# A change to a kernel

A Trainium2 kernel in Tile for eight cores. Each change is traced through the code before it is run; then its result is given, and at the end why.

## The inputs

From the reference program:

~~~python
D_MODEL = 2048
BATCH = 1
SEQ = 512
DEPTH = 1
D_MIX = D_MODEL
ROPE_THETA = 10000.0
RMS_EPS = 1e-6
NEG_INF = -1e30
TINY = 1e-30
Q_BLOCK = 128
WIDTH_A = D_MIX // 2
HEAD_DIM_A = 128
N_HEADS_A = WIDTH_A // HEAD_DIM_A
N_KV_A = 2
GROUP_A = N_HEADS_A // N_KV_A
KV_A = N_KV_A * HEAD_DIM_A
CMP_BLOCK = 32
CMP_STRIDE = 16
CMP_HIDDEN = 256
SEL_BLOCK = 64
SEL_TOPK = 16
SEL_Q_CHUNK = 32
WIN_A = 512
FORCE_SCORE = 1e4
WIDTH_B = D_MIX - WIDTH_A
HEAD_DIM_B = 64
N_HEADS_B = WIDTH_B // HEAD_DIM_B
N_KV_B = 2
GROUP_B = N_HEADS_B // N_KV_B
KV_B = N_KV_B * HEAD_DIM_B
WIN_B = 128
IN_SIZES = (WIDTH_A, KV_A, KV_A, KV_A, KV_A, KV_A, KV_A, WIDTH_A, 3 * N_HEADS_A,
            WIDTH_B, KV_B, KV_B, WIDTH_B)
D_IN = 2 * WIDTH_A + 6 * KV_A + 3 * N_HEADS_A + 2 * WIDTH_B + 2 * KV_B
kernel_name = 'nsa_swa_sink_hybrid_block'
_drawn_inputs = setup_float32
def setup_float32(seed: int = 0) -> dict:
    key = jax.random.key(0)
    ks = jax.random.split(key, 12)
    def nrm(k, shape, scale):
        return jax.random.normal(k, shape, jnp.float32) * scale
    flat_in = CMP_BLOCK * HEAD_DIM_A
    return {
        'x': nrm(ks[0], (BATCH, SEQ, D_MODEL), 1.0),
        'w_in': nrm(ks[1], (DEPTH, D_MODEL, D_IN), D_MODEL ** -0.5),
        'cmp_k_w1': nrm(ks[2], (DEPTH, flat_in, CMP_HIDDEN), flat_in ** -0.5),
        'cmp_k_w2': nrm(ks[3], (DEPTH, CMP_HIDDEN, HEAD_DIM_A), CMP_HIDDEN ** -0.5),
        'cmp_v_w1': nrm(ks[4], (DEPTH, flat_in, CMP_HIDDEN), flat_in ** -0.5),
        'cmp_v_w2': nrm(ks[5], (DEPTH, CMP_HIDDEN, HEAD_DIM_A), CMP_HIDDEN ** -0.5),
        'cmp_k_pos': nrm(ks[6], (DEPTH, CMP_BLOCK, HEAD_DIM_A), 0.1),
        'cmp_v_pos': nrm(ks[7], (DEPTH, CMP_BLOCK, HEAD_DIM_A), 0.1),
        'sinks': nrm(ks[8], (DEPTH, N_HEADS_B), 1.0),
        'w_out': nrm(ks[9], (DEPTH, D_MIX, D_MODEL), D_MIX ** -0.5),
        'norm_g': 1.0 + nrm(ks[10], (DEPTH, D_MODEL), 0.01),
        'final_g': 1.0 + nrm(ks[11], (D_MODEL,), 0.01),
    }
def setup_float32(seed=0):
    import zlib
    import numpy as np
    out = dict(_drawn_inputs(seed))
    spreads = {}
    factors = {'cmp_k_w1': 2.782,
     'cmp_k_w2': 2.803,
     'cmp_k_pos': 8.0,
     'cmp_v_pos': 12.824,
     'sinks': 36.586,
     'norm_g': 8.0,
     'final_g': 33.758}
    for name, (base, spread) in spreads.items():
        noise = np.random.default_rng([zlib.crc32(name.encode()), seed]).standard_normal(out[name].shape)
        drawn = base * np.exp(spread * noise) if base else spread * noise
        out[name] = __import__('jax').numpy.asarray(drawn.astype(out[name].dtype))
    for name, factor in factors.items():
        out[name] = (out[name] * factor).astype(out[name].dtype)
    return out
def setup_inputs():
    return {k: jnp.asarray(v).astype(jnp.bfloat16) for k, v in setup_float32(0).items()}
~~~

## The kernel

This version passes the check below.

~~~python
import contextlib
import numpy as np
import concourse.bass as bass
from concourse import mybir
from concourse.libnrt import PhysicalAddress, get_dma_mask_from_physical, logical_to_physical_core_id
bf = mybir.dt.bfloat16
fh = mybir.dt.float16
f32 = mybir.dt.float32
AF = mybir.ActivationFunctionType
OP = mybir.AluOpType
AX = mybir.AxisListType
RG = [list(range(8))]
NEG = -1e30
def input_shard_spec():
    a = ("core_a", "core_b", "hbm")
    return {
        "cmp_k_w1": (None, a, None),
        "cmp_v_w1": (None, a, None),
        "cmp_k_pos": (None, a, None),
        "cmp_v_pos": (None, a, None),
        "sinks": (None, ("core_a", "core_b")),
        "w_out": (None, None, a),
        "final_g": (a,),
    }
def _tables():
    import ml_dtypes
    tok = np.stack([np.r_[np.arange(0, 128), np.arange(384, 512)],
                    np.r_[np.arange(128, 256), np.arange(256, 384)]])
    inv128 = 10000.0 ** (-np.arange(0, 128, 2) / 128)
    inv64 = 10000.0 ** (-np.arange(0, 64, 2) / 64)
    a128 = np.concatenate([inv128, inv128])[:, None]
    a64 = np.concatenate([inv64] * 4)[:, None]
    tq = np.zeros((2, 128, 4, 256), np.float32)
    for th in range(2):
        t = tok[th][None, :]
        tq[th, :, 0] = np.cos(a128 * t)
        tq[th, :, 1] = np.sin(a128 * t) * np.where(np.arange(128) < 64, 1, -1)[:, None]
        tq[th, :, 2] = np.cos(a64 * t)
        tq[th, :, 3] = np.sin(a64 * t)
    ab = np.zeros((8, 128, 2), np.float32)
    ab[:, :, 0] = 1.0
    ab[2:4, :, 0] = 0.0
    ab[2:4, :, 1] = 1.0
    tkb = np.zeros((8, 128, 2, 2, 32), np.float32)
    tkb[:, :, 0] = 1.0
    for th in range(2):
        for s in range(2):
            t = tok[th][s * 128:(s + 1) * 128][:, None]
            tkb[6 + th, :, 0, s] = np.cos(t * inv64[None])
            tkb[6 + th, :, 1, s] = np.sin(t * inv64[None])
    q, k = np.arange(128)[:, None], np.arange(128)[None]
    tu = np.concatenate([np.where(k <= q, 0, NEG), np.where(k > q, 0, NEG)], 1)
    cm = np.zeros((2, 128, 66), np.float32)
    for th in range(2):
        for s in range(2):
            c = np.arange(32)[None]
            ok = (c * 16 + 31 <= tok[th][s * 128:(s + 1) * 128][:, None]) & (c < 31)
            cm[th, :, s * 32:(s + 1) * 32] = np.where(ok, 0, NEG)
            cm[th, :, 64 + s] = ok.any(1)
    p64 = np.zeros((128, 128), np.float32)
    for m in range(128):
        if m % 64 < 32:
            p64[m + 32, m] = -1
        else:
            p64[m - 32, m] = 1
    cb = p64.astype(np.float16)
    b16 = ml_dtypes.bfloat16
    return (tq.reshape(2, 128, 1024).astype(np.float16), ab, tkb.reshape(8, 128, 128).astype(np.float16), tu.astype(b16), cm.astype(b16), cb)
def kernel(tc, ins, outs):
    nc = tc.nc
    out = outs[0][0].rearrange("(n p) d -> n p d", p=128)
    x = ins["x"][0]
    w_in = ins["w_in"][0]
    tq_d, ab_d, tkb_d, tu_d, cm_d, cb_d = [nc.inline_tensor(a, name="ct%d" % n) for n, a in enumerate(_tables())]
    sp, pe, dve, act, pool = nc.sync, nc.tensor, nc.vector, nc.scalar, nc.gpsimd
    vpid = dve.partition_id()
    vg = vpid // 4
    vth = vpid % 2
    ppid = pe.partition_id()
    pth = ppid % 2
    qpid = pool.partition_id()
    qth = qpid % 2
    Dep, Cls, Rsn = mybir.DependencyInfo, mybir.DependencyClass, mybir.DependencyReason
    def nosync(a, b):
        return
    def after(a, b):
        tc.add_manual_dep(a.ins, b.ins.name, Dep(Cls.Sync, Rsn.DATA), reason="gate")
    ET = mybir.EngineType
    with tc.sbuf_pool(name="sb", bufs=1) as sb, tc.sbuf_pool(name="wk", bufs=2) as wk, \
            tc.psum_pool(name="ps", bufs=2) as ps, contextlib.ExitStack() as stack, \
            tc.manual_schedule(engines={ET.PE, ET.DVE, ET.Activation, ET.SP, ET.Pool}):
        def mm_bank(shape, dt=f32):
            return ps.tile(shape, dt, name="mm", tag="mm", bufs=2)
        def ss_bank(shape, dt=f32):
            return ps.tile(shape, dt, name="ss", tag="ss", bufs=2)
        def tt_bank():
            return ps.tile([128, 8, 128], fh, name="tt", tag="tt", bufs=2)
        def tt32_bank(shape):
            return ps.tile(shape, f32, name="tt32", tag="tt", bufs=2)
        cexp = sb.tile([128, 2], f32, name="cexp")
        dve.memset(cexp[:], -0.5)
        ep = sb.tile([128, 2, 8], f32, name="ep")
        dve.memset(ep[:], 1e-6 / 8)
        ep2 = sb.tile([128, 16], f32, name="ep2")
        dve.memset(ep2[:], 1e-6 / 16)
        junk = sb.tile([128, 8], f32, name="junk")
        idt = sb.tile([128, 128], fh, name="idt")
        pm = sb.tile([128, 128], fh, name="pm")
        idh, pm64 = idt[:], pm[:]
        act.activation(junk[:, 0:2], cexp[:], AF.Abs_reciprocal_sqrt)
        gr = sb.tile([16, 128], bf, name="gr")
        gr2 = sb.tile([8, 128], bf, name="gr2")
        pool.dma_start(out=gr[:], in_=ins["norm_g"][0].rearrange("(k p) -> k p", p=128))
        pool.memset(idh, 0.0)
        pool.affine_select(out=idh, in_=idh, compare_op=OP.not_equal, fill=1.0, base=0, pattern=[[-1, 128]], channel_multiplier=1)
        pool.dma_start(out=gr2[0:4], in_=ins["cmp_k_pos"][0])
        pool.dma_start(out=gr2[4:8], in_=ins["cmp_v_pos"][0])
        xt = sb.tile([128, 2, 2048], bf, name="xt", tag="xt", bufs=1)
        xrow = x.rearrange("(n p) d -> n p d", p=128)
        w4 = w_in.rearrange("(k p) n -> p k n", p=128)
        wkk = sb.tile([128, 16, 256], bf, name="wkk", tag="w", bufs=4)
        for arm in tc.SwitchCoreId([ET.SP], n=128):
            par = arm.logical % 2
            rk = arm.logical % 8
            ck = rk // 2 * 256 + rk // 6 * 256 + 1024
            for c in range(0, 2048, 512):
                sp.dma_start(out=xt[:, 0, c:c + 512], in_=xrow[par, :, c:c + 512])
            sp.dma_start(out=xt[:, 1, 0:1024], in_=xrow[3 - par, :, 0:1024])
            sp.dma_start(out=wkk[:, 0:4], in_=w4[:, 0:4, ck:ck + 256])
            sp.dma_start(out=xt[:, 1, 1024:2048], in_=xrow[3 - par, :, 1024:2048])
            for k in range(4, 16, 4):
                sp.dma_start(out=wkk[:, k:k + 4], in_=w4[:, k:k + 4, ck:ck + 256])
        pid = sp.partition_id()
        ci = pid // 2
        th = pid % 2
        def load_w(name, col, parts=1, gate=None, tag="w", bufs=4):
            t = sb.tile([128, 16, 256], bf, name=name, tag=tag, bufs=bufs)
            n = 16 // parts
            for q in range(parts):
                load_part(t, col, q * n, (q + 1) * n, gate if q == 0 else None)
            return t
        def load_part(t, col, k0, k1, gate):
            d = sp.dma_start(out=t[:, k0:k1], in_=w4[:, k0:k1, bass.ds(col, 256)])
            if gate is not None:
                after(d, gate)
        i2 = pid // 4
        i3 = pid // 6
        tq = sb.tile([128, 4, 256], fh, name="tq")
        tqv = tq_d.rearrange("v p f -> p v f")[:, bass.ds(th, 1), :].rearrange("p v (a b) -> p (v a) b", a=4)
        sp.dma_start(out=tq[:, 0:2], in_=tqv[:, 0:2])
        ab = sb.tile([128, 2], f32, name="ab")
        sp.dma_start(out=ab[:], in_=ab_d.rearrange("v p f -> p v f")[:, bass.ds(pid, 1), :].rearrange("p v f -> p (v f)"))
        cv = ci * 512 + i2 * 652 + i3 * 652 + 1792
        wv = load_w("wv", cv, 4)
        tkb = sb.tile([128, 2, 2, 32], fh, name="tkb")
        sp.dma_start(out=tkb[:], in_=tkb_d.rearrange("v p f -> p v f")[:, bass.ds(pid, 1), :].rearrange("p v (a b c) -> p (v a) b c", a=2, b=2))
        tu = sb.tile([128, 256], bf, name="tu")
        sp.dma_start(out=tu[:], in_=tu_d[:, :])
        wqa = load_w("wqa", ci * 256, 2)
        w1 = sb.tile([128, 2, 4, 256], bf, name="w1")
        vr = sb.tile([128, 8, 2, 128], fh, name="vr")
        kr = sb.tile([128, 8, 256], fh, name="kr")
        hr = sb.tile([128, 8, 128], fh, name="hr")
        yr = [sb.tile([128, 8, 256], bf, name="yr%d" % s) for s in range(2)]
        yb = [sb.tile([128, 8, 256], bf, name="yb%d" % s) for s in range(2)]
        er = [sb.tile([128, 8, 130], f32, name="er%d" % t) for t in range(4)]
        cc = stack.enter_context(tc.collective(replica_groups=RG, shared_outs=[t[:] for t in (kr, vr, hr, *yr, *yb, *er)], sems=11))
        nsem = iter(cc.sems)
        def exchange(dst_ap, src_ap, dst, a2a=False):
            sem = next(nsem)
            if a2a:
                n = cc.remote_dma_broadcast_einops(dst_ap, src_ap, remote_sem=sem, rearrange="R p S f -> S p R f")
            else:
                n = cc.remote_dma_broadcast_einops(dst_ap, src_ap, remote_sem=sem, repeat="R p f -> S p R f")
            cc.wait_inc(sem, n, acquire=[dst[:]])
        wz_ = sb.tile([128, 512], fh, name="wz_")
        dve.memset(wz_[:], 0)
        KB = sb.tile([128, 2, 4, 128], fh, name="KB")
        VB = sb.tile([128, 2, 2, 2, 128], fh, name="VB")
        Pc = sb.tile([128, 4, 128], fh, name="Pc")
        hsv = sb.tile([128, 2, 128], fh, name="hsv")
        KC = sb.tile([128, 2, 2, 33, 4], fh, name="KC")
        mkA = sb.tile([128, 8, 256], fh, name="mkA")
        mkB = sb.tile([128, 8, 256], fh, name="mkB")
        mk = sb.tile([128, 6, 128], bf, name="mk")
        mk1 = sb.tile([128, 4, 128], bf, name="mk1")
        mk0 = sb.tile([128, 3, 256], bf, name="mk0")
        pool.memset(mkA[:, :, 128:256], 0)
        ones = sb.tile([128, 128], fh, name="ones")
        dve.memset(ones[:], 16.0)
        wrm = ps.tile([128, 512], f32, name="oA", tag="oA", bufs=1)
        def warm(n):
            for _ in range(n):
                pe.matmul(wrm[:], wz_[:, 0:128], wz_[:], start=True, stop=True)
        pe.matmul(wrm[:, 0:128], wz_[:, 0:128], wz_[:, bass.ds(pth * 128, 128)], start=True, stop=True)
        warm(1)
        ssq = sb.tile([128, 2, 8], f32, name="ssq")
        rst = sb.tile([128, 2], f32, name="rst")
        hT = sb.tile([128, 16, 2, 128], fh, name="hT")
        hR = sb.tile([128, 16, 2, 128], fh, name="hR")
        rB = sb.tile([128, 2, 128], fh, name="rB")
        gf = sb.tile([128, 16], f32, name="gf")
        pg = ss_bank([128, 16])
        def jn():
            return wk.tile([128, 512], bf, name="jn", bufs=3)
        def msq(s):
            ms = mss[s] = wk.tile([128, 1], f32, name="ms")
            dve.scalar_tensor_tensor(junk[:, 0:8], ssq[:, s], 1.0 / 2048, ep[:, 0], OP.mult, OP.add, accum_out=ms[:])
        def rsq(s):
            act.activation(rst[:, s:s + 1], mss[s][:], AF.Abs_reciprocal_sqrt)
        mss = {}
        def diag(s, eng):
            dg = wk.tile([128, 128], fh, name="dg")
            eng.tensor_scalar(dg[:], idh, rst[:, s:s + 1], None, OP.mult)
            dgs.append(dg)
        dgs = []
        dve.tensor_copy(junk[:, 2:4], wz_[:, bass.ds(vpid // 6, 2)])
        dve.tensor_copy(junk[:, 2:4], wz_[:, bass.ds(vg + vpid % 4, 2)])
        pool.tensor_copy(junk[:, 4:6], wz_[:, bass.ds(qth, 2)])
        pR = ps.tile([128, 3, 128], f32, name="pR", tag="oB", bufs=1)
        def spread(s, eng):
            pe.matmul(pR[:, s], ones[:], dgs[s][:], start=True, stop=True)
            eng(rB[:, s], pR[:, s])
        def norm(s, q, eng):
            eng.tensor_tensor(hT[:, 4 * q:4 * q + 4, s], hR[:, 4 * q:4 * q + 4, s], rB[:, s:s + 1].to_broadcast([128, 4, 128]), OP.mult)
        def sqd(s, a, b, j):
            dve.scalar_tensor_tensor(jn()[:, 0:b - a], xt[:, s, a:b], 1.0, xt[:, s, a:b], OP.mult, OP.mult, accum_out=ssq[:, s, j:j + 1])
        def sqa(s, a, b, j):
            act.activation(jn()[:, 0:b - a], xt[:, s, a:b], AF.Square, accum_out=ssq[:, s, j:j + 1])
        dve.memset(ssq[:], 0)
        sqp = wk.tile([128, 2, 512], bf, name="tz", bufs=2)
        pT = {}
        def tgroup(s, q):
            p = pT[s, q] = ((ss_bank, mm_bank, tt32_bank, tt32_bank), (ss_bank, mm_bank, ss_bank, tt32_bank))[s][q]([128, 4, 128])
            for k in range(4):
                kk = q * 4 + k
                pe.matmul(p[:, k], xt[:, s, kk * 128:(kk + 1) * 128], idh, start=True, stop=True)
        def evac(s, q, on_dve, parts=1, mid=None):
            p = pT[s, q]
            if on_dve:
                n = 4 // parts
                for a in range(0, 4, n):
                    dve.tensor_tensor(hR[:, q * 4 + a:q * 4 + a + n, s], p[:, a:a + n], gf[:, q * 4 + a:q * 4 + a + n].unsqueeze(2).to_broadcast([128, n, 128]), OP.mult)
            else:
                for k in range(4):
                    kk = q * 4 + k
                    if k == 2 and mid:
                        mid()
                    act.activation(hR[:, kk, s], p[:, k], AF.Copy, scale=gf[:, kk:kk + 1])
        def kpart(k0, k1):
            for k in range(k0, k1):
                for c in range(2):
                    pe.matmul(pk[:, c], wkk[:, k, c * 128:(c + 1) * 128], hR[:, k].rearrange("p s t -> p (s t)"), start=False, stop=(k == 15 and c == 1))
        tgroup(0, 0)
        pe.matmul(pg[:], gr[:], idh[0:16, 0:16], start=True, stop=True)
        tgroup(0, 1)
        tgroup(0, 2)
        tgroup(0, 3)
        for q in range(4):
            sqd(0, q * 512, q * 512 + 256, 2 * q)
            sqa(0, q * 512 + 256, q * 512 + 512, 2 * q + 1)
            if q == 1:
                dve.tensor_scalar(gf[:], pg[:], 1.0 / 16, None, OP.mult)
        evac(0, 0, True, 2)
        msq(0)
        evac(0, 1, False, 1, lambda: rsq(0))
        for c in range(2):
            pool.tensor_tensor(sqp[:, c], xt[:, 1, c * 512:c * 512 + 512], xt[:, 1, c * 512:c * 512 + 512], OP.mult)
        tgroup(1, 0)
        tgroup(1, 1)
        evac(1, 0, True, 2)
        diag(0, dve)
        evac(0, 2, True)
        evac(1, 1, False)
        pk = ps.tile([128, 2, 256], f32, name="pk", tag="oA", bufs=1)
        for st in range(2):
            for k in range(4):
                for c in range(2):
                    pe.matmul(pk[:, c, st * 128:st * 128 + 128], wkk[:, k, c * 128:(c + 1) * 128], hR[:, k, st], start=(k == 0 and c == 0 and st == 0), stop=False)
        spread(0, act.copy)
        tgroup(1, 2)
        tgroup(1, 3)
        pe.matmul(pR[:, 2, 0:8], gr2[:], idh[0:8, 0:8], start=True, stop=True)
        evac(0, 3, False)
        evac(1, 2, True)
        evac(1, 3, True)
        for q in range(3):
            norm(0, q, pool)
        for c in range(2):
            dve.tensor_scalar(jn()[:], sqp[:, c], 1.0, 0.0, OP.mult, OP.add, accum_out=ssq[:, 1, c:c + 1])
        sqd(1, 1024, 1536, 2)
        sqa(1, 1536, 2048, 3)
        kpart(4, 8)
        kpart(8, 12)
        msq(1)
        rsq(1)
        norm(0, 3, dve)
        diag(1, dve)
        tk = sb.tile([128, 2, 256], fh, name="tk")
        dve.tensor_scalar(tk[:, 0], tq[:, 0], ab[:, 0:1], ab[:, 1:2], OP.mult, OP.add)
        dve.tensor_scalar(tk[:, 1], tq[:, 1], ab[:, 0:1], None, OP.mult)
        kpart(12, 14)
        spread(1, act.copy)
        kpart(14, 16)
        norm(1, 0, dve)
        norm(1, 3, pool)
        pool.memset(KB[:], 0)
        pool.memset(VB[:], 0)
        pool.memset(Pc[:], 0)
        pool.memset(hsv[:], 0)
        def masks():
            pool.memset(mk[:, 1], NEG)
            pool.memset(mk[:, 2], 0)
            pool.memset(mk1[:], 0)
            pool.tensor_copy(mk[:, 0], tu[:, 0:128])
            pool.tensor_copy(mk[:, 3], tu[:, 0:128])
            pool.tensor_copy(mk[:, 4], tu[:, 128:256])
            pool.tensor_copy(mk[:, 5], tu[:, 0:128])
            mkf = mk[:].rearrange("p a b -> p (a b)")
            pool.tensor_copy(mk1[:, 1], mkf[:, bass.ds(qth * 128, 128)])
            pool.tensor_copy(mk1[:, 3], mkf[:, bass.ds(qth * 128 + 256, 128)])
            pool.tensor_copy(mk0[:, 0], mkf[:, bass.ds(qth * 256, 256)])
            pool.tensor_copy(mk0[:, 1], mkf[:, bass.ds(qth * 512, 256)])
            pool.tensor_copy(mk0[:, 2], mkf[:, bass.ds(qth * 128 + 384, 256)])
        def unit_chunk(p, w, c, k0, k1, last=None):
            m = None
            for k in range(k0, k1):
                m = pe.matmul(p[:, c], w[:, k, c * 128:(c + 1) * 128], hT[:, k].rearrange("p s t -> p (s t)"), start=(k == 0), stop=(k == 15))
                if k == 0 and last is not None:
                    nosync(m, last)
            return m
        def unit(w):
            p = mm_bank([128, 2, 256])
            unit_chunk(p, w, 1, 0, 16, unit_chunk(p, w, 0, 0, 16))
            return p
        def rope_raw(p, scale):
            raw = wk.tile([128, 512], fh, name="raw")
            act.activation(raw[:], p[:].rearrange("p c t -> p (c t)"), AF.Copy, scale=scale)
            return raw
        def rope_mul(raw, cos, sin):
            rv = raw[:].rearrange("p (c t) -> p c t", c=2)
            t1 = wk.tile([128, 2, 256], fh, name="t1")
            t2 = wk.tile([128, 2, 256], fh, name="t2")
            dve.tensor_tensor(t1[:], rv, cos.unsqueeze(1).to_broadcast([128, 2, 256]), OP.mult)
            dve.tensor_tensor(t2[:], rv, sin.unsqueeze(1).to_broadcast([128, 2, 256]), OP.mult)
            return t1, t2
        def rope_dve(p, cos, sin, dst):
            raw = wk.tile([128, 512], fh, name="raw")
            rv = raw[:].rearrange("p (c t) -> p c t", c=2)
            dve.tensor_tensor(rv, p[:], rB[:].rearrange("p s t -> p (s t)").unsqueeze(1).to_broadcast([128, 2, 256]), OP.mult)
            norm(1, 1, dve)
            norm(1, 2, dve)
            t1 = wk.tile([128, 2, 256], fh, name="t1")
            t2 = wk.tile([128, 2, 256], fh, name="t2")
            dve.tensor_tensor(t1[:], rv, cos.unsqueeze(1).to_broadcast([128, 2, 256]), OP.mult)
            for a, b in ((0, 64), (64, 0)):
                dve.tensor_tensor(t2[a:a + 64], rv[b:b + 64], sin[b:b + 64].unsqueeze(1).to_broadcast([64, 2, 256]), OP.mult)
            return dve.tensor_tensor(dst[:], t1[:], t2[:], OP.add)
        def rope_rot(t, pm, dst):
            pr = ss_bank([128, 512])
            pe.matmul(pr[:], idh, t[0][:].rearrange("p c t -> p (c t)"), start=True, stop=False)
            pe.matmul(pr[:], pm, t[1][:].rearrange("p c t -> p (c t)"), start=False, stop=True)
            return act.copy(dst[:].rearrange("p c t -> p (c t)"), pr[:])
        mineV = sb.tile([128, 2, 4, 2, 128], fh, name="mineV")
        mineK = sb.tile([128, 2, 256], fh, name="mineK")
        rope_dve(pk, tk[:, 0], tk[:, 1], mineK)
        for d in range(2):
            gK = act.copy(mkA[:, 4 * d:4 * d + 4, 0:128].rearrange("p j (b l) -> p j b l", l=4), mineK[:].rearrange("p c t -> p (c t)").rearrange("p (b j l) -> p j b l", j=4, l=4))
        dve.tensor_copy(mkB[:].rearrange("p (g j) t -> p g j t", g=2), mineK[:].unsqueeze(2).to_broadcast([128, 2, 4, 256]))
        act.activation(junk[:, 0:2], ep[:, 0, 0:2], AF.Tanh)
        pv = mm_bank([128, 2, 256])
        def vpart(k0, k1):
            for s in range(2):
                for k in range(k0, k1):
                    pe.matmul(pv[:, s], hT[:, k, s], wv[:, k], start=(k == 0 and s == 0), stop=(k == 15 and s == 1))
        vpart(0, 8)
        vpart(8, 16)
        semK = next(nsem)
        for arm in tc.SwitchCoreId([ET.Pool], n=256):
            nK = cc.remote_dma_broadcast_einops(kr[:], (mkB if arm.logical % 8 > 3 else mkA)[:], remote_sem=semK, rearrange="R p S f -> S p R f")
        cc.wait_inc(semK, nK, acquire=[kr[:]])
        wqb = sb.tile([128, 16, 256], bf, name="wqb", tag="w", bufs=4)
        for q in range(4):
            load_part(wqb, ci * 256 + 3608, 4 * q, 4 * q + 4, gK if q == 1 else None)
        sp.dma_start(out=w1[:, 0], in_=ins["cmp_k_w1"][0].rearrange("(l d) h -> d l h", d=128))
        masks()
        pv4 = pv[:].rearrange("p s (b d) -> p s b d", d=64)
        pvc = pv[:, :, 0:128].rearrange("p s (c d) -> p s c d", d=32)
        mvf = mineV[:, :, 0].rearrange("p g s (a d) -> p s g a d", d=64)
        tc_ = sb.tile([128, 2, 4, 32], f32, name="tc_")
        ts_ = sb.tile([128, 2, 4, 32], f32, name="ts_")
        rb = sb.tile([128, 2, 6, 32], fh, name="rb")
        dve.tensor_tensor(tc_[:], pvc, tkb[:, 0].unsqueeze(2).to_broadcast([128, 2, 4, 32]), OP.mult)
        dve.tensor_tensor(ts_[:], pvc, tkb[:, 1].unsqueeze(2).to_broadcast([128, 2, 4, 32]), OP.mult)
        act.copy(mvf[:, :, 1, 1], pv4[:, :, 3])
        act.copy(rb[:, :, 4:6].rearrange("p s c d -> p s (c d)"), pv4[:, :, 2])
        vf = vpid // 6
        rbf = rb[:].rearrange("p s c d -> p s (c d)")
        dve.tensor_tensor(rb[:, :, 0:4:2], tc_[:, :, 0:4:2], ts_[:, :, 1:4:2], OP.subtract)
        dve.tensor_tensor(rb[:, :, 1:4:2], tc_[:, :, 1:4:2], ts_[:, :, 0:4:2], OP.add)
        act.copy(mvf[:, :, 0, 0], rb[:, :, 0:2].rearrange("p s c d -> p s (c d)"))
        dve.tensor_copy(mvf[:, :, 0, 1], rbf[:, :, bass.ds(vf * 64 + 64, 64)])
        dve.tensor_copy(mvf[:, :, 1, 0], rbf[:, :, bass.ds(128 - vf * 64, 64)])
        mv8 = mineV[:].rearrange("p g j s f -> p g j (s f)")
        gV = dve.tensor_copy(mv8[:, :, 1:4], mv8[:, :, 0:1].to_broadcast([128, 2, 3, 256]))
        exchange(vr[:].rearrange("p r s f -> p r (s f)"), mv8.rearrange("p g j f -> p (g j) f"), vr, True)
        d = sp.dma_start(out=w1[:, 1], in_=ins["cmp_v_w1"][0].rearrange("(l d) h -> d l h", d=128))
        after(d, gV)
        for t in range(4):
            pool.memset(er[t][:], 0)
        sp.dma_start(out=tq[:, 2:4], in_=tqv[:, 2:4])
        snk = sb.tile([128, 4], bf, name="snk")
        sp.dma_start(out=snk[:], in_=ins["sinks"][0:1, :].to_broadcast([128, 4]))
        krv = kr[:, :, 0:128].rearrange("p (i h) f -> p i h f", h=2)
        KCt = KC[:, :, :, 0:32].rearrange("p i g (t x) l -> p i g t (x l)", x=8)
        tsl = [slice(0, 4, 3), slice(1, 3)]
        mlr = sb.tile([128, 2, 4, 2, 32], fh, name="mlr")
        SA, SB = 128 ** -0.5, 0.125
        qa = sb.tile([128, 2, 256], fh, name="qa")
        def qa_head(c, p, k0, k1):
            for k in range(k0, k1):
                pe.matmul(p[:], wqa[:, k, c * 128:(c + 1) * 128], hT[:, k].rearrange("p s t -> p (s t)"), start=(k == 0), stop=(k == 15))
        def qa_raw(c, p):
            raw = wk.tile([128, 256], fh, name="qraw")
            act.activation(raw[:], p[:], AF.Copy, scale=SA)
            return raw
        def qa_rope(c, raw):
            t1 = wk.tile([128, 256], fh, name="qt1")
            t2 = wk.tile([128, 256], fh, name="qt2")
            dve.tensor_tensor(t1[:], raw[:], tq[:, 0], OP.mult)
            for a, b in ((0, 64), (64, 0)):
                dve.tensor_tensor(t2[a:a + 64], raw[b:b + 64], tq[b:b + 64, 1], OP.mult)
            dve.tensor_tensor(qa[:, c], t1[:], t2[:], OP.add)
        pq = [mm_bank([128, 256]), ss_bank([128, 256])]
        qa_head(0, pq[0], 0, 8)
        qa_head(1, pq[1], 0, 8)
        qa_head(0, pq[0], 8, 16)
        qr0 = qa_raw(0, pq[0])
        qa_head(1, pq[1], 8, 16)
        qr1 = qa_raw(1, pq[1])
        qa_rope(0, qr0)
        for kv in range(2):
            for h in range(2):
                dve.tensor_copy(KCt[:, kv, :, tsl[h]], krv[:, kv, h].rearrange("p (g s x) -> p g s x", g=2, s=2))
        qb = sb.tile([128, 2, 256], fh, name="qb")
        pqb = mm_bank([128, 2, 256])
        unit_chunk(pqb, wqb, 0, 0, 4)
        wza = load_w("wza", ci * 256 + 2560, 2)
        sp.dma_start(out=pm64, in_=cb_d[:, :])
        nm = sb.tile([128, 2, 2, 2], f32, name="nm")
        sums = sb.tile([128, 2, 2, 2], f32, name="sums")
        sc = sb.tile([128, 2, 2, 2], f32, name="sc")
        PA = [sb.tile([128, 2, 2, 256], fh, name="PA0"), sb.tile([128, 2, 2, 512], fh, name="PA1")]
        qsl = [slice(0, 128), slice(128, 256)]
        sp1 = {}
        def neg_masked(p, mask, init, acc):
            t = wk.tile([128, 512], f32, name="st", bufs=5)[:, 0:p.shape[-1]]
            dve.tensor_tensor_reduce(out=t, in0=p, in1=mask, scale=-1.0, scalar=init, op0=OP.add, op1=OP.min, accum_out=acc)
            return t
        def s1a(h, br):
            p = ss_bank([128, 4, 128])
            pe.matmul(p[:].rearrange("p (r s) x -> p r (s x)", r=2), qa[:, h, qsl[1]], kr[:, 4 + 2 * br:6 + 2 * br], start=True, stop=True)
            sp1[h, br] = neg_masked(p[:].rearrange("p a b -> p (a b)"), mk1[:].rearrange("p a b -> p (a b)"), 3e38, nm[:, 1, h, br:br + 1])
        def e1a(h, br):
            act.activation(PA[1][:, h, br], sp1[h, br], AF.Exp, bias=nm[:, 1, h, br:br + 1], scale=-1.0, accum_out=sums[:, 1, h, br:br + 1])
        def s0a(h, between=()):
            p = ss_bank([128, 2, 256])
            for br in range(2):
                pe.matmul(p[:, br].rearrange("p (r x) -> p r x", r=2), qa[:, h, qsl[0]], kr[:, 4 + 2 * br:6 + 2 * br, 0:128], start=True, stop=True)
            ts = []
            for br in range(2):
                ts.append(neg_masked(p[:, br], mk0[:, 0], 3e38, nm[:, 0, h, br:br + 1]))
                for f in between[br:br + 1]:
                    f()
            for br in range(2):
                act.activation(PA[0][:, h, br], ts[br], AF.Exp, bias=nm[:, 0, h, br:br + 1], scale=-1.0, accum_out=sums[:, 0, h, br:br + 1])
        PB = [sb.tile([128, 4, 256], fh, name="PB%d" % s) for s in range(2)]
        nmb = sb.tile([128, 2, 4], f32, name="nmb")
        smb = sb.tile([128, 2, 4], f32, name="smb")
        es = sb.tile([128, 2, 4], f32, name="es")
        KBf = KB[:].rearrange("p e a b -> p e (a b)")
        spb = {}
        def sB(s, pr_, between=()):
            pb = ss_bank([128, 2, 256])
            for e in range(2):
                hh = 2 * pr_ + e
                if s == 0:
                    pe.matmul(pb[:, e].rearrange("p (r x) -> p r x", r=2), qb[:, pr_, qsl[0]], KB[:, e, 0:4:2], start=True, stop=True)
                else:
                    pe.matmul(pb[:, e, 0:128], qb[:, pr_, qsl[1]], KBf[:, e, bass.ds(pth * 128 + 128, 128)], start=True, stop=True)
                    pe.matmul(pb[:, e, 128:256], qb[:, pr_, qsl[1]], KB[:, e, 3], start=True, stop=True)
            for e in range(2):
                hh = 2 * pr_ + e
                spb[s, hh] = neg_masked(pb[:, e], mk0[:, 1 + s], nsk[:, hh:hh + 1], nmb[:, s, hh:hh + 1])
                for f in between[e:e + 1]:
                    f()
        def eB(s, pr_):
            for e in range(2):
                hh = 2 * pr_ + e
                act.activation(PB[s][:, hh], spb[s, hh], AF.Exp, bias=nmb[:, s, hh:hh + 1], scale=-1.0, accum_out=smb[:, s, hh:hh + 1])
        def sB_sink(s):
            dve.tensor_tensor(es[:, s], nmb[:, s], nsk[:], OP.subtract)
            act.activation(es[:, s], es[:, s], AF.Exp)
        def p_mini_a(s, hs):
            todo = [lambda: dve.tensor_scalar(sc[:, s, hs], sums[:, s, hs], 1e-30, None, OP.max),
                    lambda: dve.reciprocal(sc[:, s, hs], sc[:, s, hs]),
                    lambda: dve.tensor_tensor(sc[:, s, hs], sc[:, s, hs], gth[:, s, hs, 1:3], OP.mult)]
            return todo
        def p_mul_a(s, hs, e):
            for h in range(hs.start, hs.stop):
                for br in range(2):
                    e.tensor_scalar(PA[s][:, h, br], PA[s][:, h, br], sc[:, s, h, br:br + 1], 1.0, OP.mult, OP.mult)
        def p_scale_a(s, hs, e=dve):
            for f in p_mini_a(s, hs):
                f()
            p_mul_a(s, hs, e)
        rb16 = sb.tile([128, 2, 4], fh, name="rb16")
        def b_inv(s):
            dve.scalar_tensor_tensor(smb[:, s], smb[:, s], 1e-30, es[:, s], OP.max, OP.add)
            with nc.allow_low_precision(reason="probabilities are fp16"):
                dve.reciprocal(rb16[:, s], smb[:, s])
            pool.tensor_copy(rbx[:, s], rb16[:, s].unsqueeze(2).to_broadcast([128, 4, 64]))
        rbx = sb.tile([128, 2, 4, 64], fh, name="rbx")
        Rp = {}
        def b_spread(s):
            Rp[s] = ss_bank([128, 2, 128])
            for pr_ in range(2):
                pe.matmul(Rp[s][:, pr_], rbx[:, s, 2 * pr_:2 * pr_ + 2].rearrange("p a b -> p (a b)"), idh, start=True, stop=True)
        def b_fold(s):
            dve.scalar_tensor_tensor(zs[s][:, 2:4], Rp[s][:], 0.5, zs[s][:, 2:4], OP.mult, OP.mult)
        PAT = [sb.tile([128, 8, 128], fh, name="PAT0"), sb.tile([128, 2, 8, 128], fh, name="PAT1")]
        PBT = [sb.tile([128, 8, 128], fh, name="PBT%d" % s) for s in range(2)]
        PcT = sb.tile([128, 4, 128], fh, name="PcT")
        def t1a(h, eng):
            pt = tt_bank()
            for br in range(2):
                for b in range(4):
                    pe.transpose(pt[:, br * 4 + b], PA[1][:, h, br, b * 128:(b + 1) * 128], idh)
            eng(PAT[1][:, h], pt[:])
        def t0a(eng):
            pt = tt_bank()
            for h in range(2):
                for br in range(2):
                    for b in range(2):
                        pe.transpose(pt[:, h * 4 + br * 2 + b], PA[0][:, h, br, b * 128:(b + 1) * 128], idh)
            eng(PAT[0][:], pt[:])
        def tB(s, eng):
            pt = tt_bank()
            for hh in range(4):
                for b in range(2):
                    pe.transpose(pt[:, hh * 2 + b], PB[s][:, hh, b * 128:(b + 1) * 128], idh)
            if eng is None:
                return pt
            eng(PBT[s][:], pt[:])
        o, ob = [None, None], [None, None]
        def pvA(s, h):
            prs = []
            for br in range(2):
                for b in range(4 if s else 2):
                    prs.append((vr[:, 2 * br + b // 2, b % 2] if s else vr[:, 2 * br + b, 0], PAT[1][:, h, br * 4 + b] if s else PAT[0][:, h * 4 + br * 2 + b]))
            prs.append((vc[:], PcT[:, s * 2 + h]))
            for j, (l, r) in enumerate(prs):
                pe.matmul(o[s][:, h], l, r, start=(j == 0), stop=(j == len(prs) - 1))
        def pvB(s, pr_):
            for j in range(4):
                pe.matmul(ob[s][:, 2 + pr_], VB[:, j // 2, s, j % 2], PBT[s][:, (2 * pr_ + j // 2) * 2 + j % 2], start=(j == 0), stop=(j == 3))
        pz = [None, None]
        zs = [sb.tile([128, 4, 128], bf, name="zs%d" % s) for s in range(2)]
        def zpair(s, k0):
            if k0 == 0:
                pz[s] = [mm_bank([128, 4, 128])] * 4
            for c in range(2):
                for k in range(k0, k0 + 8):
                    pe.matmul(pz[s][c][:, c], wza[:, k, c * 128:c * 128 + 128], hT[:, k, s], start=(k == 0 and c == 0), stop=(k == 15 and c == 1))
        def zc(s, c):
            if c == 0:
                pz[s] = [mm_bank([128, 4, 128])] * 4
            if s == 0 and c == 2:
                pz[s] = pz[s][:2] + [mm_bank([128, 4, 128])] * 2
            w = wza if c < 2 else wzb
            for k in range(16):
                pe.matmul(pz[s][c][:, c], w[:, k, (c % 2) * 128:(c % 2) * 128 + 128], hT[:, k, s], start=(k == 0), stop=(k == 15))
        tzs = {}
        def zmul(s, c0, c1):
            dve.scalar_tensor_tensor(zs[s][:, c0:c1], tzs[s][:, c0:c1], 1.0, pz[s][c0][:, c0:c1], OP.add, OP.mult)
        def zfin(s, c0, c1, mul=True):
            tz = tzs[s] = wk.tile([128, 4, 128], f32, name="tz", bufs=2)
            act.activation(tz[:, c0:c1], pz[s][c0][:, c0:c1], AF.Tanh, scale=0.5)
            if mul:
                zmul(s, c0, c1)
        y = [sb.tile([128, 4, 128], bf, name="y%d" % s) for s in range(2)]
        def ymul(s, c0, c1, dst):
            dve.tensor_tensor(y[s][:, c0:c1], (ob if c0 else o)[s][:, c0:c1], zs[s][:, c0:c1], OP.mult)
            exchange(dst[:], y[s][:, c0:c1].rearrange("p a b -> p (a b)"), dst)
        qa_rope(1, qr1)
        s1a(0, 0)
        e1a(0, 0)
        s1a(0, 1)
        e1a(0, 1)
        unit_chunk(pqb, wqb, 0, 4, 14)
        for kv in range(2):
            dve.tensor_copy(mlr[:, kv, :, :, 31], pR[:, 2, 4 * kv:4 * kv + 4].unsqueeze(2).to_broadcast([128, 4, 2]))
        for kv in range(2):
            for g in range(2):
                src = KC[:, kv, g, bass.ds(vg, 31)].rearrange("p c l -> p l c")
                dve.tensor_copy(mlr[:, kv, :, g, 0:31], src)
        gt = sb.tile([128, 2, 2, 3], f32, name="gt")
        vrf = vr[:].rearrange("p r s f -> p (r s f)")
        for s in range(2):
            dve.tensor_copy(gt[:, s].rearrange("p a b -> p (a b)"), vrf[:, bass.ds((vpid % 2) * 256 + ((vpid % 4) // 2) * 6 - vg * 116 + (1024 + 116 + s * 128), 6)])
        kbr = sb.tile([128, 4, 2, 64], fh, name="kbr")
        dve.tensor_copy(kbr[:], vr[:, 6:8].rearrange("p r s f -> p (r s) f")[:, :, 0:64].unsqueeze(2).to_broadcast([128, 4, 2, 64]))
        gth = sb.tile([128, 2, 2, 3], f32, name="gth")
        act.activation(gth[:], gt[:], AF.Tanh, scale=0.5)
        nsk = sb.tile([128, 4], f32, name="nsk")
        pool.tensor_scalar(nsk[:], snk[:], -1.0, None, OP.mult)
        pool.tensor_scalar(gth[:], gth[:], 1.0, 0.25, OP.add, OP.mult)
        s1a(1, 0)
        e1a(1, 0)
        unit_chunk(pqb, wqb, 0, 14, 16)
        unit_chunk(pqb, wqb, 1, 0, 4)
        s1a(1, 1)
        unit_chunk(pqb, wqb, 1, 4, 8)
        pkb = tt_bank()
        for t in range(4):
            pe.transpose(pkb[:, t], kbr[:, t].rearrange("p a b -> p (a b)"), idh)
        ph = ps.tile([128, 4, 64], f32, name="ph", tag="oB", bufs=1)
        for kv in range(2):
            for ht in range(2):
                for l in range(4):
                    pe.matmul(ph[:, kv * 2 + ht], w1[:, kv, l, ht * 128:(ht + 1) * 128], mlr[:, kv, l].rearrange("p a b -> p (a b)"), start=(l == 0), stop=(l == 3))
        mineH = sb.tile([128, 2, 4, 128], fh, name="mineH")
        for g in range(2):
            gH = act.copy(mineH[:, g].rearrange("p j (a b) -> p j a b", b=32), ph[:, :, g * 32:g * 32 + 32].unsqueeze(1).to_broadcast([128, 4, 4, 32]))
        exchange(hr[:], mineH[:].rearrange("p g j f -> p (g j) f"), hr, True)
        wzb = load_w("wzb", ci * 256 + 4888, 2, gate=gH, tag="xt", bufs=1)
        cm = sb.tile([128, 66], bf, name="cm")
        sp.dma_start(out=cm[:], in_=cm_d.rearrange("v p f -> p v f")[:, bass.ds(th, 1), :].rearrange("p v f -> p (v f)"))
        w2 = sb.tile([128, 2, 2, 128], bf, name="w2")
        for kv, n in enumerate(("cmp_k_w2", "cmp_v_w2")):
            sp.dma_start(out=w2[:, kv], in_=ins[n][0].rearrange("(t p) d -> p t d", p=128))
        wo = sb.tile([128, 16, 256], bf, name="wo", tag="w", bufs=4)
        sp.dma_start(out=wo[:], in_=ins["w_out"][0].rearrange("(k p) n -> p k n", p=128))
        xres = sb.tile([128, 4, 256], bf, name="xres")
        sp.dma_start(out=xres[:], in_=x.rearrange("(n p) d -> p n d", p=128)[:, :, bass.ds(pid * 256, 256)])
        fg = sb.tile([128, 256], bf, name="fg")
        sp.dma_start(out=fg[:], in_=ins["final_g"][None, :].to_broadcast([128, 256]))
        h4 = sb.tile([128, 6, 128], f32, name="h4")
        hsum = sb.tile([128, 4, 32], f32, name="hsum")
        hb = sb.tile([128, 4, 32], f32, name="hb")
        pool.tensor_tensor(h4[:, 0:4], hr[:, 0:4], hr[:, 4:8], OP.add)
        pool.tensor_tensor(h4[:, 4:6], h4[:, 0:2], h4[:, 2:4], OP.add)
        pool.tensor_tensor(hsum[:].rearrange("p a b -> p (a b)"), h4[:, 4], h4[:, 5], OP.add)
        pool.tensor_tensor(hb[:], hsum[:], hsum[:, :, 31:32].to_broadcast([128, 4, 32]), OP.add)
        p_scale_a(1, slice(0, 1))
        dve.tensor_copy(KB[64:128, 1], pkb[64:128, 0:4])
        unit_chunk(pqb, wqb, 1, 8, 16)
        e1a(1, 1)
        qraw = rope_raw(pqb, SB)
        s0a(0)
        rt = rope_mul(qraw, tq[:, 2], tq[:, 3])
        act.copy(KB[0:64, 0], pkb[0:64, 0:4])
        t1a(0, dve.tensor_copy)
        zpair(1, 0)
        rope_rot(rt, pm64, qb)
        mini = p_mini_a(1, slice(1, 2))
        mini[0]()
        s0a(1, mini[1:])
        p_mul_a(1, slice(1, 2), pool)
        zpair(1, 8)
        sB(1, 0)
        eB(1, 0)
        htn = sb.tile([128, 4, 32], f32, name="htn")
        act.activation(htn[:], hb[:], AF.Tanh, scale=0.5)
        hsk = sb.tile([128, 2, 32], fh, name="hsk")
        pool.tensor_scalar(htn[:], htn[:], 0.5, 0.5, OP.mult, OP.add)
        pool.tensor_tensor(hsk[:], htn[:, 0:2], hb[:, 0:2], OP.mult)
        pool.tensor_tensor(hsv[:, :, 0:31], htn[:, 2:4, 0:31], hb[:, 2:4, 0:31], OP.mult)
        pool.tensor_tensor(gth[:, :, :, 0], gth[:, :, :, 0], cm[:, 64:66].unsqueeze(2).to_broadcast([128, 2, 2]), OP.mult)
        mini = p_mini_a(0, slice(0, 2))
        mini[0]()
        sB(1, 1, mini[1:])
        p_mul_a(0, slice(0, 2), pool)
        zc(0, 0)
        eB(1, 1)
        sB(0, 0)
        sB_sink(1)
        eB(0, 0)
        t1a(1, dve.tensor_copy)
        for e in range(2):
            pool.tensor_copy(VB[:, e, 0, :, e * 64:e * 64 + 64], vr[:, 6:8, 0, 64:128])
            pool.tensor_copy(VB[:, e, 1, 0, e * 64:e * 64 + 64], vrf[:, bass.ds(qth * 128 + (6 * 256 + 128 + 64), 64)])
            pool.tensor_copy(VB[:, e, 1, 1, e * 64:e * 64 + 64], vr[:, 7, 1, 64:128])
        zc(1, 2)
        pkc = ps.tile([128, 160], f32, name="pkc", tag="oB", bufs=1)
        for ht in range(2):
            pe.matmul(pkc[:, 0:32], w2[:, 0, ht], hsk[:, ht], start=(ht == 0), stop=(ht == 1))
        for ht in range(2):
            pe.matmul(pkc[:, 32:160], hsv[:, ht], w2[:, 1, ht], start=(ht == 0), stop=(ht == 1))
        kvc = sb.tile([128, 160], fh, name="kvc")
        dve.tensor_copy(kvc[:], pkc[:])
        kc, vc = kvc[:, 0:32], kvc[:, 32:160]
        sB(0, 1)
        ptb = tB(1, None)
        pcs = ps.tile([128, 4, 32], f32, name="pcs", tag="oA", bufs=1)
        for s in range(2):
            for h in range(2):
                pe.matmul(pcs[:, s * 2 + h], qa[:, h, qsl[s]], kc[:], start=True, stop=False)
                pe.matmul(pcs[:, s * 2 + h], idh, cm[:, s * 32:s * 32 + 32], start=False, stop=True)
        nmc = sb.tile([128, 4], f32, name="nmc")
        smc = sb.tile([128, 4], f32, name="smc")
        dve.tensor_reduce(nmc[:], pcs[:], AX.X, OP.max, negate=True)
        for j in range(4):
            act.activation(Pc[:, j, 0:32], pcs[:, j], AF.Exp, bias=nmc[:, j:j + 1], accum_out=smc[:, j:j + 1])
        b_inv(1)
        sB_sink(0)
        dve.tensor_copy(PBT[1][:], ptb[:])
        dve.tensor_scalar(smc[:], smc[:], 1e-30, None, OP.max)
        dve.reciprocal(smc[:], smc[:])
        dve.tensor_tensor(smc[:], smc[:], gth[:, :, :, 0].rearrange("p a b -> p (a b)"), OP.mult)
        dve.tensor_tensor(Pc[:, :, 0:32], Pc[:, :, 0:32], smc[:].unsqueeze(2).to_broadcast([128, 4, 32]), OP.mult)
        zc(1, 3)
        zfin(1, 0, 4, False)
        eB(0, 1)
        t0a(act.copy)
        zc(0, 1)
        zmul(1, 0, 4)
        pt = tt_bank()
        for j in range(4):
            pe.transpose(pt[:, j], Pc[:, j], idh)
        dve.tensor_copy(PcT[:], pt[:, 0:4])
        b_spread(1)
        ob[1] = ps.tile([128, 4, 128], f32, name="ob1", tag="oB", bufs=1)
        o[1] = ps.tile([128, 4, 128], f32, name="o1", tag="oA", bufs=1)
        pvB(1, 0)
        pvB(1, 1)
        pvA(1, 0)
        pvA(1, 1)
        b_fold(1)
        ymul(1, 2, 4, yb[1])
        tB(0, act.copy)
        b_inv(0)
        ymul(1, 0, 2, yr[1])
        zc(0, 2)
        zfin(0, 0, 2)
        b_spread(0)
        o[0] = ps.tile([128, 4, 128], f32, name="o0", tag="oB", bufs=1)
        pvA(0, 0)
        pvA(0, 1)
        ymul(0, 0, 2, yr[0])
        zc(0, 3)
        ob[0] = ps.tile([128, 4, 128], f32, name="ob0", tag="oA", bufs=1)
        pvB(0, 0)
        pvB(0, 1)
        zfin(0, 2, 4)
        b_fold(0)
        ymul(0, 2, 4, yb[0])
        def fin_half(t, p, c):
            jk = wk.tile([128, 128], bf, name="jkh", bufs=2)
            act.activation(jk[:], p[:], AF.Square, accum_out=er[t][:, 0, 128 + c:129 + c])
            dve.tensor_tensor(er[t][:, 0, c * 64:c * 64 + 64].bitcast(bf), p[:], fg[:, c * 128:c * 128 + 128], OP.mult)
        def oproj_last(t, mid):
            for c in range(2):
                p = (mm_bank, ss_bank)[c]([128, 128])
                cs = slice(c * 128, c * 128 + 128)
                pe.matmul(p[:], idh, xres[:, t, cs], start=True, stop=False)
                for part in range(2):
                    for j in range(8):
                        q, i = j // 4, j % 4
                        pe.matmul(p[:], (yb if part else yr)[0][:, 2 * i + t, q * 128:q * 128 + 128], wo[:, part * 8 + 2 * i + q, cs],
                                  start=False, stop=(part == 1 and j == 7))
                if c:
                    mid()
                fin_half(t, p, c)
        def fin_mine(t, p, mid=None):
            rs = wk.tile([128, 256], f32, name="rs", bufs=2)
            dve.tensor_tensor(rs[:], p[:], xres[:, t], OP.add)
            jk = wk.tile([128, 256], bf, name="jk", bufs=2)
            act.activation(jk[:], rs[:], AF.Square, accum_out=er[t][:, 0, 128:129])
            if mid:
                mid()
            dve.tensor_tensor(er[t][:, 0, 0:128].bitcast(bf), rs[:], fg[:], OP.mult)
        def gather0(t):
            sem = next(nsem)
            for arm in tc.SwitchCoreId([ET.Pool], n=256):
                r, base = arm.logical % 8, arm.logical - arm.logical % 8
                par = arm.node_id_4 & 1
                phys = [logical_to_physical_core_id(base + q, par, trn_type="TRN2") for q in range(8)]
                masks = [get_dma_mask_from_physical(q, phys[0]) for q in phys]
                pa = PhysicalAddress.from_phys(phys[0], node_id=arm.node_id_4)
                if r:
                    cc.remote_dma(er[t][:, r], er[t][:, 0], remote_sem=sem, pid=pa.pnc, routing_id=pa.rid, dma_engine_mask=masks[r])
                else:
                    cc.wait_inc(sem, sum(bin(m).count("1") for m in masks[1:]), acquire=[er[t][:]])
        frs, obs, obw = {}, {}, {}
        def fin_a(t):
            fs = wk.tile([128, 1], f32, name="fs")
            jf = wk.tile([128, 8, 2], f32, name="jf")
            dve.scalar_tensor_tensor(jf[:], er[t][:, :, 128:130], 1.0 / 2048, ep2[:].rearrange("p (a b) -> p a b", b=2), OP.mult, OP.add, accum_out=fs[:])
            fr = frs[t] = sb.tile([128, 1], f32, name="fr%d" % t)
            act.activation(fr[:], fs[:], AF.Abs_reciprocal_sqrt)
        def fin_b(t, q, n):
            if t % 2 not in obw:
                obw[t % 2] = sb.tile([128, 2, 8, 256], bf, name="obw%d" % (t % 2), tag="w", bufs=4)
            ob = obs[t] = obw[t % 2][:, t // 2]
            dve.tensor_scalar(ob[:, q:q + n], er[t][:, q:q + n, 0:128].bitcast(bf), frs[t][:], None, OP.mult)
        def fin_c(t, cuts=(0, 4, 8)):
            for arm in tc.SwitchCoreId([ET.SP], n=256):
                if arm.logical % 8 == 0:
                    for a, b in zip(cuts, cuts[1:]):
                        sp.dma_start(out=out[t][:, a * 256:b * 256], in_=obs[t][:, a:b].rearrange("p r f -> p (r f)"))
        pt4 = {}
        def oproj(t, part):
            sl, th_ = (1, 0 if t == 3 else 1) if t > 1 else (0, t)
            first = part == (1 if sl else 0)
            if first:
                pt4[t] = (ss_bank, tt32_bank, mm_bank, ss_bank)[t]([128, 256])
            for j in range(8):
                c, i = j // 4, j % 4
                pe.matmul(pt4[t][:], (yb if part else yr)[sl][:, 2 * i + th_, c * 128:c * 128 + 128], wo[:, part * 8 + 2 * i + c],
                          start=(first and j == 0), stop=(not first and j == 7))
        act.activation(junk[:, 0:2], ep[:, 0, 0:2], AF.Abs_reciprocal_sqrt)
        oproj(3, 1)
        oproj(3, 0)
        fin_mine(3, pt4[3])
        gather0(3)
        oproj(2, 1)
        oproj(2, 0)
        fin_mine(2, pt4[2])
        gather0(2)
        oproj(0, 0)
        oproj(0, 1)
        fin_a(3)
        fin_b(3, 0, 4)
        fin_mine(0, pt4[0])
        gather0(0)
        fin_b(3, 4, 4)
        fin_c(3)
        fin_a(2)
        oproj_last(1, lambda: fin_b(2, 0, 4))
        gather0(1)
        fin_b(2, 4, 4)
        fin_c(2)
        fin_a(0)
        fin_b(0, 0, 4)
        fin_b(0, 4, 4)
        fin_c(0)
        fin_a(1)
        fin_b(1, 0, 2)
        fin_b(1, 2, 2)
        fin_b(1, 4, 4)
        fin_c(1, (0, 2, 4, 8))
~~~

## The check

Each version is built for the chip and then run in the instruction-level simulator with its race detector on. The run must end, and the outputs must be finite and agree with the reference within bounds. A version can fail by a data race, a semaphore race, a deadlock, NaN or inf, wrong values, a read of memory that it has not written, or a refusal by the build. The simulator fills memory that was never written with NaN and refuses most reads of bytes that still belong to an earlier tile. Tile gives a tile its slot at its first write; tiles of one tag take their slots in the order in which the code first writes them, while other ready work may be reordered; a deadlock over slots is found when the kernel is built. The race detector takes semaphore waits and drains, with what follows from them, as order. Queue order serves between TensorE's matmuls and transposes, except in the row-tile case below; on another engine it does not order a compute instruction's write after an earlier compute instruction's read, whatever the distance. It also counts as data races, when nothing orders them, two engines on one PSUM bank and 32-partition quadrant, reads included; two matmuls from different row tiles of one tiling mode into one bank and quadrant; and two Pool instructions in which different Q7 cores both read or both write the same 16 partitions, the cores being counted from each operand's start partition. A wait on an engine's compute instruction covers its earlier compute instructions. Most reads of SBUF or PSUM bytes last written under another tensor's name are refused, padding included.

## Change 1, to the kernel above

~~~diff
--- before.py
+++ after.py
@@ -201,6 +201,7 @@
         rB = sb.tile([128, 2, 128], fh, name="rB")
         gf = sb.tile([128, 16], f32, name="gf")
         pg = ss_bank([128, 16])
+        jna = sb.tile([128, 768], bf, name="jna", tag="y0", bufs=1)
         def jn():
             return wk.tile([128, 512], bf, name="jn", bufs=3)
         def msq(s):
@@ -229,6 +230,7 @@
             act.activation(jn()[:, 0:b - a], xt[:, s, a:b], AF.Square, accum_out=ssq[:, s, j:j + 1])
         dve.memset(ssq[:], 0)
         sqp = wk.tile([128, 2, 512], bf, name="tz", bufs=2)
+        sqp2 = wk.tile([128, 256], bf, name="tz", bufs=2)
         pT = {}
         def tgroup(s, q):
             p = pT[s, q] = ((ss_bank, mm_bank, tt32_bank, tt32_bank), (ss_bank, mm_bank, ss_bank, tt32_bank))[s][q]([128, 4, 128])
@@ -266,6 +268,7 @@
         evac(0, 1, False, 1, lambda: rsq(0))
         for c in range(2):
             pool.tensor_tensor(sqp[:, c], xt[:, 1, c * 512:c * 512 + 512], xt[:, 1, c * 512:c * 512 + 512], OP.mult)
+        pool.tensor_tensor(sqp2[:], xt[:, 1, 1024:1280], xt[:, 1, 1024:1280], OP.mult)
         tgroup(1, 0)
         tgroup(1, 1)
         evac(1, 0, True, 2)
@@ -288,8 +291,8 @@
             norm(0, q, pool)
         for c in range(2):
             dve.tensor_scalar(jn()[:], sqp[:, c], 1.0, 0.0, OP.mult, OP.add, accum_out=ssq[:, 1, c:c + 1])
-        sqd(1, 1024, 1536, 2)
-        sqa(1, 1536, 2048, 3)
+        dve.tensor_scalar(jn()[:, 0:256], sqp2[:], 1.0, 0.0, OP.mult, OP.add, accum_out=ssq[:, 1, 2:3])
+        act.activation(jna[:], xt[:, 1, 1280:2048], AF.Square, accum_out=ssq[:, 1, 3:4])
         kpart(4, 8)
         kpart(8, 12)
         msq(1)
@@ -299,15 +302,7 @@
         tk = sb.tile([128, 2, 256], fh, name="tk")
         dve.tensor_scalar(tk[:, 0], tq[:, 0], ab[:, 0:1], ab[:, 1:2], OP.mult, OP.add)
         dve.tensor_scalar(tk[:, 1], tq[:, 1], ab[:, 0:1], None, OP.mult)
-        kpart(12, 14)
-        spread(1, act.copy)
-        kpart(14, 16)
-        norm(1, 0, dve)
-        norm(1, 3, pool)
-        pool.memset(KB[:], 0)
-        pool.memset(VB[:], 0)
-        pool.memset(Pc[:], 0)
-        pool.memset(hsv[:], 0)
+        kpart(12, 16)
         def masks():
             pool.memset(mk[:, 1], NEG)
             pool.memset(mk[:, 2], 0)
@@ -363,18 +358,27 @@
             return act.copy(dst[:].rearrange("p c t -> p (c t)"), pr[:])
         mineV = sb.tile([128, 2, 4, 2, 128], fh, name="mineV")
         mineK = sb.tile([128, 2, 256], fh, name="mineK")
+        pv = mm_bank([128, 2, 256])
+        def vpart(s, k0, k1):
+            for k in range(k0, k1):
+                pe.matmul(pv[:, s], hT[:, k, s], wv[:, k], start=(k == 0 and s == 0), stop=(k == 15 and s == 1))
+        vpart(0, 0, 4)
+        spread(1, act.copy)
+        vpart(0, 4, 8)
+        norm(1, 0, dve)
+        norm(1, 3, pool)
+        pool.memset(KB[:], 0)
+        pool.memset(VB[:], 0)
+        pool.memset(Pc[:], 0)
+        pool.memset(hsv[:], 0)
         rope_dve(pk, tk[:, 0], tk[:, 1], mineK)
+        vpart(1, 0, 8)
+        for s in range(2):
+            vpart(s, 8, 16)
         for d in range(2):
             gK = act.copy(mkA[:, 4 * d:4 * d + 4, 0:128].rearrange("p j (b l) -> p j b l", l=4), mineK[:].rearrange("p c t -> p (c t)").rearrange("p (b j l) -> p j b l", j=4, l=4))
         dve.tensor_copy(mkB[:].rearrange("p (g j) t -> p g j t", g=2), mineK[:].unsqueeze(2).to_broadcast([128, 2, 4, 256]))
         act.activation(junk[:, 0:2], ep[:, 0, 0:2], AF.Tanh)
-        pv = mm_bank([128, 2, 256])
-        def vpart(k0, k1):
-            for s in range(2):
-                for k in range(k0, k1):
-                    pe.matmul(pv[:, s], hT[:, k, s], wv[:, k], start=(k == 0 and s == 0), stop=(k == 15 and s == 1))
-        vpart(0, 8)
-        vpart(8, 16)
         semK = next(nsem)
         for arm in tc.SwitchCoreId([ET.Pool], n=256):
             nK = cc.remote_dma_broadcast_einops(kr[:], (mkB if arm.logical % 8 > 3 else mkA)[:], remote_sem=semK, rearrange="R p S f -> S p R f")
@@ -588,7 +592,7 @@
             act.activation(tz[:, c0:c1], pz[s][c0][:, c0:c1], AF.Tanh, scale=0.5)
             if mul:
                 zmul(s, c0, c1)
-        y = [sb.tile([128, 4, 128], bf, name="y%d" % s) for s in range(2)]
+        y = [sb.tile([128, 4, 128], bf, name="y%d" % s, tag="y%d" % s, bufs=1) for s in range(2)]
         def ymul(s, c0, c1, dst):
             dve.tensor_tensor(y[s][:, c0:c1], (ob if c0 else o)[s][:, c0:c1], zs[s][:, c0:c1], OP.mult)
             exchange(dst[:], y[s][:, c0:c1].rearrange("p a b -> p (a b)"), dst)
~~~

### Trace

**1. Hunks, in order.**
- `jna`: new [128,768] bf16 SBUF tile, 1536 B per partition, tag `y0`, bufs=1.
- `sqp2`: new [128,256] bf16 tile, 512 B, in pool `wk`, tag `tz`, bufs=2.
- New Pool multiply writes `sqp2` from `xt[:, 1, 1024:1280]`.
- `sqd(1, 1024, 1536, 2)` and `sqa(1, 1536, 2048, 3)` become a DVE `tensor_scalar` over `sqp2` into `ssq[:,1,2]` and an ACT Square over columns 1280:2048 into `ssq[:,1,3]`.
- `kpart(12,14)` and `kpart(14,16)` merge. `spread(1)`, two norms and four Pool memsets move down.
- `pv` and `vpart` move up, and `vpart` takes `s`. Its pieces go around `spread(1)` and `rope_dve`.
- `y` gets explicit tags `y0`, `y1`, bufs=1.

**2. Slot `y0`.** The slot grows from 1024 B to 1536 B, which is 512 B more in total. First writes in code order: `act.activation(jna[:], ...)`, then `ymul(0, 0, 2, yr[0])` into `y[0][:,0:2]`. `jna` has one accessor, and its release follows that accessor, so the DVE write of `y[0]` gets a semaphore wait on the ACT instruction. Could a read see `jna` bytes under the name `y0`? `ymul(0,0,2)` writes blocks 0 and 1, and the exchange reads `y[s][:, c0:c1]`, the same blocks. `ymul(0,2,4)` does likewise for 2 and 3. The last 512 B of the slot lie outside the `y[0]` access patterns. No foreign byte is read.

**3. Tag `tz`.** The tiles are, in first-write order: `sqp` (2048 B), `sqp2` (512 B), the f32 `tz` of `zfin(1,0,4,False)` (2048 B), that of `zfin(0,0,2)`, that of `zfin(0,2,4)`. With two slots these take 0, 1, 0, 1, 0. The third waits for the DVE reads of `sqp`, the fourth for the DVE read of `sqp2`, both issued long before. The fifth waits for `zmul(1, 0, 4)`, which precedes it. Does a partly written `tz` get read whole? `zfin(0,0,2)` writes `tz[:,0:2]` and `zmul` reads `tzs[s][:, c0:c1]` with 0:2; the last uses 2:4 on both sides. Every read is covered, and the slot size stays 2048 B.

**4. The sum of squares of tile 1.** Columns: 0 takes 0–511, 1 takes 512–1023 (both from `sqp`), 2 takes 1024–1279, 3 takes 1280–2047. The widths 512+512+256+768 add to 2048, with no overlap. Columns 4–7 keep the zero of `dve.memset(ssq[:], 0)`. `msq(1)` comes after all four writers in code and reads all eight columns, so Tile makes it wait for the ACT column too. The `tensor_scalar` with `accum_out` has exactly the form used for `sqp`. Rounding 256 more squares to bf16 changes a 2048-term mean by far less than the bf16 data does. The new Pool operands are all SBUF, which is legal for an engine barred from PSUM. The 768-wide junk output would not fit the 512-wide `jn`, but it goes to `jna[:]`, 768 wide.

**5. `jn` rotation.** Before, tile 1 took four `jn` tiles after those of tile 0; now it takes three, since ACT uses `jna`. With bufs=3 each reuse waits for an earlier junk write, and all such writes are issued earlier. No cycle can arise from one tile fewer.

**6. The `pv` bank.** Tag `mm`, in first-write order: `pT[0,1]`, `pT[1,1]`, `pv`, then `pq[0]`. So `pv` takes the slot of `pT[0,1]`, read by the ACT evacuation `evac(0, 1, False, ...)`, which is issued well earlier. Nothing else with tag `mm` lay between the old and new places, so the order of that tag is unchanged.

**7. The `pv` accumulation group.** Shape [128,2,256] f32 is 2048 B, one bank. The issue order is s=0 k=0..3, s=0 k=4..7, s=1 k=0..7, s=0 k=8..15, s=1 k=8..15. `start` holds only at s=0, k=0, the first matmul, and clears the bank's bits. At s=1, k=0 no start is given; the Trainium skill's PSUM page says that such a matmul overwrites where the bit is clear, and columns 256–511 are still clear. `stop` falls at s=1, k=15, the last. Does `spread(1)` in the middle clear these bits? It writes `pR[:, 1]`, tag `oB`, another bank. Both halves sum 16 terms.

**8. Sources of `vpart`.** `vpart(0,0,8)` needs `hT[:,0:8,0]`, from `norm(0,0)` and `norm(0,1)` on Pool, both earlier. `vpart(1,0,8)` needs `norm(1,0)` and `norm(1,1)`. The second sits inside `rope_dve`, which is called just before it. `vpart(0,8,16)` needs `norm(0,2)` and `norm(0,3)`. `vpart(1,8,16)` needs `norm(1,2)`, also in `rope_dve`, and `norm(1,3, pool)`, traced before `rope_dve`. Every write precedes its read in tracing, so the tracked dependency is a read after a write.

**9. Merged `kpart` and the moved `spread(1)`.** `kpart(12,16)` ends at k=15, c=1 with `stop`; `pk` is read only in `rope_dve`, later. `spread(1)` uses `dgs[1]`, written by `diag(1, dve)` above it. It writes `rB[:,1]` before `norm(1,0)`, `norm(1,3)` and `rope_dve` read it. Its `start=True` clears bits, not data, so `pR[:,2,0:8]` survives for the later `mlr` copies. TensorE against ACT on that bank stays serialized by Tile.

**10. Can the manual orders lock?** PE: `kpart`, `vpart(0,0,4)` (needs the `wv` DMAs and Pool norms), `spread(1)` (needs DVE `diag(1)`). The `wv` DMAs stand on SP behind ungated loads and use a fresh `w` slot. `diag(1)` needs ACT `rsq(1)`, which needs DVE `msq(1)`, which needs Pool's `sqp2`; that depends only on `xt`. DVE `norm(1,0)` then waits for the ACT copy of `pR[:,1]`. `vpart(1,0,8)` waits for DVE's norms, and `rope_dve` waits for `pk`, already issued on PE. All edges point backwards in code.

**11. Pool memsets.** `KB`, `VB`, `Pc` and `hsv` are still zeroed before `masks()`, and before the first fills (`KB[64:128, 1]`, `VB[:, e, ...]`, `Pc[:, j, 0:32]`, `hsv[:, :, 0:31]`). All start at partition 0, so the cores' shares stay aligned.

**12. Forecast.** No fault emerged. The riskiest new access is the DVE write of `y[0]` over `jna`'s slot; the shared tag with bufs=1 closes it, because the release waits on ACT's only access. Next is the split `pv` group, closed by `start=(k == 0 and s == 0)` with that matmul still first. The version should pass.

Verdict before the run: it passes the check (chance of passing: 93 in 100).

### Result

The version passed the check.

## Why change 1 passed

A near version read memory that it had not written, or went out of bounds:

~~~text
concourse.bass_interp.WorkerFailure: Worker process crashed during simulation: 1 (exit code 1), 2 (exit code 1), 3 (exit code 1), 4 (exit code 1), 5 (exit code 1), 6 (exit code 1), 7 (exit code 1), 8 (exit code 1)
Worker 1 raised RuntimeError: Attempt to read data for sbuf tensor hT_1466 (id: 48) accessed memory that's uninitialized
(The other workers' errors are in this exception's `raised`, and on stderr.)
~~~

From that version to this one:

~~~diff
--- before.py
+++ after.py
@@ -372,8 +372,8 @@
         pool.memset(Pc[:], 0)
         pool.memset(hsv[:], 0)
+        rope_dve(pk, tk[:, 0], tk[:, 1], mineK)
         vpart(1, 0, 8)
         for s in range(2):
             vpart(s, 8, 16)
-        rope_dve(pk, tk[:, 0], tk[:, 1], mineK)
         for d in range(2):
             gK = act.copy(mkA[:, 4 * d:4 * d + 4, 0:128].rearrange("p j (b l) -> p j b l", l=4), mineK[:].rearrange("p c t -> p (c t)").rearrange("p (b j l) -> p j b l", j=4, l=4))
~~~

The easiest place to break was the split `vpart`. `norm(1, 1, dve)` and `norm(1, 2, dve)` are called only inside `rope_dve`; they write `hT[:, 4:8, 1]` and `hT[:, 8:12, 1]`. `vpart(1, 0, 8)` reads `hT[:, k, s]` for k 0 to 7 at s=1, and `vpart(1, 8, 16)` reads the rest. In the passing version `rope_dve(pk, tk[:, 0], tk[:, 1], mineK)` stands before `vpart(1, 0, 8)`, so both writes are traced first and the matmuls get a read-after-write wait. The pieces placed before `rope_dve` use s=0 only, whose blocks 0 to 7 come from `norm(0, 0)` and `norm(0, 1)`.

The near version has the same calls with `rope_dve` below them. Then `hT[:, 4:12, 1]` has no writer in the traced code before the reads, and no wait can be made for a later write. Its message names `hT` and uninitialized memory; the first offending read is likely the matmul at s=1, k=4, as blocks 0 to 3 come from `norm(1, 0, dve)`.

The deciding rule comes from the code and the message: a dependency runs from the accesses already traced, and here a helper hides two writers. The kernel before the change also called `rope_dve` before any `vpart`.

On a chip. No chip run of this version is shown, and a pass in the simulator leaves that open.

The trace in hindsight. The forecast was right. Step 8 decided it: it listed each source of `vpart` and placed `norm(1,1)` and `norm(1,2)` inside `rope_dve`, "which is called just before it". The near version's run confirms that this order carries the case. The pass settles, in the simulator, the doubts over the `y0` slot that `jna` shares, the five tiles of tag `tz`, and the `pv` group started once. None of the steps rested on left-out lines.

To carry over. When matmuls are split and moved around a helper call, list which blocks of their operand the helper itself writes, and check that every piece reading those blocks stays after the call.
